# A change to a kernel

A Trainium2 kernel in raw Bass. Each change is traced through the code before it is run; then its result is given, and at the end why.

## The inputs

From the reference program:

~~~python
D_MODEL = 1024
BATCH = 1
SEQ = 256
DEPTH = 1
GDN_HEADS = 8
GDN_DK = 128
GDN_DV = 128
GDN_CONV = 4
CHUNK = 64
SC_WIDTH = D_MODEL
SC_CONV = 3
D_FF_RAW = (8 * D_MODEL + 2) // 3
D_FF = (D_FF_RAW + 255) // 256 * 256
EPS = 1e-6
N_MOD = 6
QK_W = GDN_HEADS * GDN_DK
V_W = GDN_HEADS * GDN_DV
QKV_W = 2 * QK_W + V_W
Q_OFF = 0
K_OFF = Q_OFF + QK_W
V_OFF = K_OFF + QK_W
Z_OFF = V_OFF + V_W
A_OFF = Z_OFF + V_W
BETA_OFF = A_OFF + GDN_HEADS
SCB_OFF = BETA_OFF + GDN_HEADS
SCC_OFF = SCB_OFF + SC_WIDTH
SCX_OFF = SCC_OFF + SC_WIDTH
GA_OFF = SCX_OFF + SC_WIDTH
GB_OFF = GA_OFF + D_MODEL
IN_COLS = GB_OFF + D_MODEL
DEPTH_2 = 2
N_MIXERS = 2
N_GLA = (DEPTH_2 + 1) // 2
N_MLA = DEPTH_2 // 2
GLA_HEADS = 4
GLA_DK = D_MODEL // 2 // GLA_HEADS
GLA_DV = D_MODEL // GLA_HEADS
GLA_GATE_RANK = 16
GLA_TAU = 16.0
GLA_CHUNK = 64
MLA_HEADS = 8
MLA_NOPE = 128
MLA_ROPE = 64
MLA_VDIM = 128
MLA_Q_RANK = 384
MLA_KV_RANK = 256
ROPE_THETA = 10000.0
Q_BLOCK = 128
def setup_inputs(seed=0):
    out = dict(first_inputs(seed))
    for name, value in second_inputs(seed + 1).items():
        if name != "x":
            out[name + "_2"] = value
    return out
def setup_inputs(seed=0):
    import zlib
    import numpy as np
    out = dict(_drawn_inputs(seed))
    spreads = {}
    factors = {'norm1_w': 5.473,
     'gdn_norm_w': 8.0,
     'norm2_w': 8.0,
     'norm_mix_2': 2.739,
     'norm_ffn_2': 3.241,
     'gla_g_out_2': 5.718,
     'mla_g_q_2': 8.0,
     'mla_g_kv_2': 8.0,
     'final_norm_2': 2.864}
    for name, (base, spread) in spreads.items():
        noise = np.random.default_rng([zlib.crc32(name.encode()), seed]).standard_normal(out[name].shape)
        drawn = base * np.exp(spread * noise) if base else spread * noise
        out[name] = jnp.asarray(drawn.astype(out[name].dtype))
    for name, factor in factors.items():
        out[name] = (out[name] * factor).astype(out[name].dtype)
    return out
~~~

## The kernel

This version passes the check below. Parts that the changes do not touch are left out, as marked.

~~~python
from contextlib import ExitStack
import numpy as np
import concourse.bass as bass
from concourse import mybir
F32 = mybir.dt.float32
F32R = mybir.dt.float32r
I32 = mybir.dt.int32
ALU = mybir.AluOpType
ACT = mybir.ActivationFunctionType
AX_X = mybir.AxisListType.X
P = 128
EPS = 1e-6
LOG_EXP = "natural_log_exp_and_others"
CHUNK = 64
LEVELS = 6
# ... lines 16 to 45 left out
class SplitStream:
    SLOTS = 4
# ... lines 48 to 72 left out
def program(nc, a, out):
    x, c1, c2, pos = a["x"], a["c"], a["c_2"], a["positions_2"]
    SEQ, D = x.shape[1:]
    KB = D // P
    NT = SEQ // P
    NCH = SEQ // CHUNK
    H1 = a["gdn_a_log"].shape[1]
# ... lines 80 to 97 left out
    ADA = 512
    T = SEQ
    ctx = ExitStack()
    with ctx:
        S = Signals(ctx, nc)
# ... lines 103 to 109 left out
        SLOT = KB * P
# ... lines 111 to 115 left out
        w_raw = sb("w_raw", [P, SplitStream.SLOTS, SLOT])
# ... lines 117 to 123 left out
        ada_w = sb("ada_w", [P, 2, KB // 2, ADA])
# ... lines 125 to 146 left out
        cact = sb("cact", [P, 2 * KB + 1, 47])
# ... lines 148 to 244 left out
        att_l = piece((NT, LEVELS, CHUNK))
# ... lines 246 to 278 left out
        acc3 = piece((3, ADA))
# ... lines 280 to 293 left out
        Stream.slots_filled, Stream.slot_user, Stream.blocks, SplitStream.pieces, SplitStream.last_piece = {}, {}, 0, 0, {}
        st_h1 = SplitStream(H1, 9, slots=3)
        st_p = SplitStream(1, 3 * KB, slots=3)
        PA, O1 = KB, 2 * KB
        for at in range(SplitStream.RINGS, 2 * HALF):
            Stream.slot_user[at] = st_p.end
        st_f1, st_d1 = SplitStream(FB // 2, 4), SplitStream(KB // 2, 8)
        st_h2 = SplitStream(H2, 6, slots=3)
# ... lines 302 to 304 left out
        st_f2, st_d2 = SplitStream(FB // 2, 4), SplitStream(KB // 2, 8)
        for at in H1_SLOTS:
            Stream.slot_user[at] = st_f2.end
        LAT = SplitStream.RINGS
        st_lat = Stream(1, 1, LAT, wide=6)
        LAT_PARTS = [(f"landed{LAT}", range(0, 2)), ("lat_landed1", range(2, 5)), ("lat_landed2", range(5, KB))]
# ... lines 311 to 314 left out
        st_f3, st_d3 = SplitStream(FB // 2, 4), SplitStream(KB // 2, 8)
# ... lines 316 to 320 left out
        SPREAD1 = [2, 6, 10, 0, 8] + [4, 2] * (LEVELS - 1) + [2] + [2] * 6 + [0]
# ... lines 322 to 336 left out
        def steps(ap):
            return ap.rearrange("p (k n) -> p k n", n=ADA)
        early = [ada_w[:, :].rearrange("p a k n -> p (a k) n")] + \
                [steps(ring[:, H1_SLOTS.start * SLOT:H1_SLOTS.start * SLOT + KB * ADA])] + \
                [steps(scratch[:, early_at:early_at + KB * ADA])] + \
                [steps(big[:, KB:3 * KB, :].rearrange("p b t -> p (b t)"))]
        A_HEAD = 1
        A_FFN1 = A_HEAD + H1
# ... lines 345 to 349 left out
        MAC_HEAD = 1
        MAC_FFN1 = MAC_HEAD + KB * (H1 - 1) + 1
        ACC_HEAD = 1 + H1 // 2
# ... lines 353 to 361 left out
        MOD_UNIT = len(early) - A_HEAD
        def row_of(k):
            return slice(k % 4 * 32, k % 4 * 32 + 32)
        acc2 = evac_wide.rearrange("p b t -> p (b t)")[:, 0:4 * T].rearrange("p (n a) -> p n a", a=ADA)
        acc4 = big[:, 2 * KB:3 * KB, :].rearrange("p b t -> p (b t)").rearrange("p (n a) -> p n a", a=ADA)
# ... lines 367 to 375 left out
        def _(sp):
            def ada_source(u):
                n = u + MOD_UNIT
                if isinstance(u, int) and n < 12:
                    return a["w_ada"][0], n * ADA
                if n < 16:
                    return a["w_ada_f"], (n - 12) * ADA
                return a["ada_w_2"][(n - 16) // 12], (n - 16) % 12 * ADA
            def load_ada(u, w=None, col=None, halves=(0, 1)):
                if w is None:
                    w, col = ada_source(u)
                for h in halves:
                    sp.wait_ge(S("ada_used"), 2 * u + h - 1)
                    rows = w[h * D // 2:(h + 1) * D // 2, bass.ds(col, ADA)].rearrange("(k p) n -> p k n", p=P)
                    sp.dma_start(ada_w[:, h], rows).then_inc(S(f"ada_landed{h}"), 16)
            def load_block(st, i, j, src):
                sp.dma_start(src[0], src[1]).then_inc(S(f"landed{st.slots[j]}"), 16)
            def stream(st, src, extra=None, used=lambda j: j):
# ... lines 394 to 399 left out
                with sp.Fori(1, st.n) as i:
# ... lines 401 to 403 left out
            def split_stream(st, src, parts, extra=None, follows=False, between=None, until=1):
                def load(i, j):
                    ks, s = parts[j % len(parts)], j % st.slots
                    dst = w_raw[:, s, 0:len(ks) * P].rearrange("p (k n) -> p k n", n=P)
# ... lines 408 to 429 left out
                if until < st.n:
                    with sp.Fori(until, st.n) as i:
# ... lines 432 to 457 left out
            for m, dst in enumerate(early):
                sp.dma_start(dst, kview(a["w_ada"][0])[:, :, m * ADA:(m + 1) * ADA]).then_inc(S(f"early{m}"), 16)
            def load_tables():
# ... lines 461 to 463 left out
                sp.dma_start(wab[:, :, :], kview(w_in)[:, :, AB_OFF:AB_OFF + 2 * H1]).then_inc(S("rows_landed"), 16)
                sp.dma_start(head_rows[:, 0, :], a["gdn_dt_bias"].broadcast_to([P, H1])).then_inc(S("rows_landed"), 16)
                sp.dma_start(head_rows[:, 1, :], a["gdn_a_log"].broadcast_to([P, H1])).then_inc(S("rows_landed"), 16)
                sp.dma_start(pos_i[:, :], pos.rearrange("a (n p) -> (a n) p", p=P)).then_inc(S("rows_landed"), 16)
            wv = kview(w_in)
            def ada1(i, j):
                if isinstance(i, int):
                    if j == st_h1.per - 1:
                        load_ada(A_HEAD)
                elif j == 4:
                    load_ada(A_HEAD + i, a["w_ada"][0], len(early) * ADA + i * ADA)
# ... lines 475 to 483 left out
            sp.wait_ge(S("head_out"), H1)
# ... lines 485 to 495 left out
            def load_latents(part):
                name, ks = LAT_PARTS[part]
                ks = slice(ks.start, ks.stop)
                if part == 0:
                    sp.wait_ge(S("gemm_done"), st_lat.free[0])
                sp.dma_start(slot(LAT, KB, MLA_COLS)[:, ks, :], kview(a["mla_w_in_2"][0])[:, ks, :]).then_inc(S(name), 16)
# ... lines 502 to 535 left out
        def _(pool):
# ... lines 537 to 555 left out
            pool.memset(cact[:, :, :], 0.0).then_inc(S("ident"), 1)
# ... lines 557 to 561 left out
            for g in range(1, 4):
                n += 1
                pool.wait_ge(S("const"), n)
                pool.tensor_tensor(row_sel[:, :], row_pick[:, 0, 0:16] if g == 1 else row_sel[:, :], row_pick[:, g, 0:16], ALU.add)                    .then_inc(S("const"), 1)
# ... lines 566 to 568 left out
            pool.memset(cact[:, 2 * KB, 31:32], 1.0).then_inc(S("ident"), 1)
            for l in range(LEVELS):
# ... lines 571 to 589 left out
                                   pattern=[[CHUNK, 2], [0, pat]], channel_multiplier=-1).then_inc(S("const"), 1)
                n += 1
            pool.wait_ge(S("const"), n)
            pool.wait_ge(S("ident"), 1)
            pool.tensor_tensor(strict[:, :], halves[:, 0, :], halves[:, 1, :], ALU.add).then_inc(S("const"), 1)
            for l in range(2, LEVELS):
                n += 1
                pool.wait_ge(S("const"), n)
                pool.tensor_tensor(strict[:, :], strict[:, :], halves[:, l, :], ALU.add).then_inc(S("const"), 1)
# ... lines 599 to 604 stand in the diff
                pe.wait_ge(S("ada_mac"), mac)
                for q in range(ADA // P):
                    mm = pe.matmul(ADA_BANK[:, q * 16:q * 16 + 16], ada_acc[:, q * P:(q + 1) * P], row_sel[:, :], start=True, stop=True)
                mm.then_inc(S("ada_sum"), 1)
            def unit_sum(mac, dst=ADA_BANK[:, 0:4], accs=(ada_acc,)):
                pe.wait_ge(S("ada_mac"), mac)
                for n, acc in enumerate(accs):
                    for q in range(ADA // P):
                        mm = pe.matmul(dst[:, 4 * n + q:4 * n + q + 1], acc[:, q * P:(q + 1) * P], ones[:, 0:1], start=True, stop=True)
                mm.then_inc(S("ada_sum"), 1)
            def acc_rows(accs, row0, mac, first=False):
                pe.wait_ge(S("ada_mac"), mac)
                for g, acc in enumerate(accs):
                    row = row0 + g
                    mm = pe.matmul(ADA_BANK[row_of(g), :], cact[:, 2 * KB, row:row + 32], acc, start=first, stop=True, skip_group_check=True)
                mm.then_inc(S("ada_rows"), 1)
            def ada_half(w, c0, row, h, first):
                for k in range(h * KB // 2, (h + 1) * KB // 2):
                    mm = pe.matmul(ADA_BANK[row_of(k), :], cact[:, c0 + k, row:row + 32], w[:, k % 4, :], start=first and h == 0, stop=h == 1,
                                   skip_group_check=True)
                return mm
            def ada_rows(u, c0, row, h, first=False):
                pe.wait_ge(S(f"ada_landed{h}"), 16 * u)
                ada_half(ada_w[:, h], c0, row, h, first).then_inc(S("ada_used"), 1)
# ... lines 629 to 657 left out
            def split_product(st, i, j, acc, x_parts, ks, kb, ready=None, part=None):
                x_high, x_low = x_parts if isinstance(x_parts, tuple) else (x_parts[:, :, 0, :], x_parts[:, :, 1, :])
                hi, lo = (w[:, j % st.slots, :].rearrange("p (k n) -> p k n", n=P) for w in (w_high, w_low))
                for n, k in enumerate(ks):
# ... lines 662 to 667 left out
                    cols = acc[:, 0:x_high.shape[-1]]
# ... lines 669 to 671 left out
                    if n == len(ks) - 1:
                        mm.then_inc(S("gemm_done"), 1)
            def ffn(n, st_f, st_d, mac, n_up, n_down, lone=False):
                m = FFN_OF[n]
                parts_made = LOW_OF[n] * KB
                def hidden(i, unit=None, up4=False):
                    first = isinstance(i, int) and i == 0
                    for j in range(4):
# ... lines 680 to 688 left out
                        if unit is not None and j == 2:
                            unit_sum(mac + KB * (unit + 1), accs=[acc4[:, 0] if lone else ada_acc])
                        if up4 and j == 2:
                            acc_rows([acc4[:, u] for u in range(4)], 0, mac + KB * 4, first=True)
                if n_down:
                    hidden(0)
                    if lone:
                        hidden(1)
                        hidden(2, unit=0)
                    with pe.Fori(3 if lone else 1, 8) as i:
                        hidden(i)
                    hidden(8, up4=True)
                    with pe.Fori(9, st_f.n) as i:
                        hidden(i)
                else:
                    for i in range(2):
                        hidden(i)
                    with pe.Fori(1, n_up) as p:
# ... lines 707 to 709 left out
                    with pe.Fori(2 * n_up + 1, st_f.n) as i:
                        hidden(i)
                pe.wait_ge(S("evacuated"), st_d.block0 + 3 - 2)
                def output(i, last=False, down4=False):
                    for j in range(8):
# ... lines 715 to 722 left out
                        if down4 and j == 2:
                            acc_rows([ada_acc[:, :]] + [acc4[:, u] for u in range(3)], 4, mac + KB * 8)
                        if down4 and j == 5:
                            ada_sum(mac + KB * 8 + 1)
                with pe.Fori(0, st_d.n - 1) as i:
# ... lines 728 to 757 left out
            for m in range(len(early)):
                pe.wait_ge(S(f"early{m}"), 16)
                for h in range(2):
                    mm = ada_half(early[m][:, h * KB // 2:(h + 1) * KB // 2, :], 0, m, h, m == 0)
                    if m == 0:
                        mm.then_inc(S("ada_used"), 1)
# ... lines 764 to 766 left out
            mm.then_inc(S("ada_rows"), 1)
            pe.wait_ge(S("ident"), 4)
            ada_sum(1)
            def gates_low(between):
# ... lines 771 to 777 left out
                for n in range(NT):
                    for k in range(KB):
                        if k % 2 == 0:
                            between(2)
                        mm = pe.matmul(bank[3][:, n * 2 * H1:(n + 1) * 2 * H1], hT[:, k, n * P:(n + 1) * P], wab[:, k, :],
                                       start=k == 0, stop=k == KB - 1)
                mm.then_inc(S("gates_done"), 1)
            def head_sums():
# ... lines 786 to 788 left out
                for n in range(NT):
                    pe.matmul(bank[4][:, n * H1:(n + 1) * H1], causal[:, :], g[:, n, :], start=True, stop=True)
                    pe.matmul(bank[4][:, (NT + n) * H1:(NT + n + 1) * H1], chunk_ones[:, :], g[:, n, :], start=True, stop=True)
                    for c in range(2):
                        k = 2 * NT + 2 * n + c
                        mm = pe.matmul(bank[4][:, k * H1:(k + 1) * H1], chunk_rows[:, c, :], g[:, n, :], start=True, stop=True)
                mm.then_inc(S("gates_done"), 1)
            def head1(i, gemm, chain):
                at, step = [0], [0]
                def some(n):
                    for _ in range(n):
                        j, k = divmod(at[0], KB)
                        if gemm:
# ... lines 802 to 805 left out
                        elif j < KB:
                            if k == 0:
                                pe.wait_ge(S("short"), 7 * H1)
# ... lines 809 to 827 left out
                if n > 1 and n % 2 or n == H1:
                    u = (n - 1) // 2 * 2 - 1
                    acc_rows([acc2[:, 0], acc2[:, 1]] if n < H1 else [acc2[:, 0]], u if n < H1 else H1 - 1, MAC_HEAD + KB * (n - 1))
                products()
                pe.wait_ge(S("hcur"), n)
                for t in range(NT):
                    mm = pe.matmul(bank[4][:, tok[t]], hcur[:, t:t + 1].broadcast_to([P, P]), causal[:, :], start=True, stop=True)
# ... lines 835 to 850 left out
                for l in range(1, LEVELS):
# ... lines 852 to 857 left out
                    if not gemm and l == 2:
                        ada_sum(MAC_FFN1)
                    pe.wait_ge(S("xs"), 5 * (n - 1) + l)
                    for t in range(NT):
                        if l < LEVELS - 1:
# ... lines 863 to 898 left out
            head1(0, True, False)
            pe.wait_ge(S("pos"), 2)
            for h in range(2):
                ada_rows(A_HEAD, 0, 0, h, first=True)
            for i in range(1, H1):
                head1(i, True, True)
            head1(H1, False, True)
            pe.wait_ge(S("evacuated"), st_p.done(0, PA - 1) + 3)
            pe.wait_ge(S("part_low"), 2)
            for j in range(2):
                split_product(st_p, 0, PA + j, bank[j], h1_parts, IN_PARTS[0], KB, part=range(H1 - 1))
            pe.wait_ge(S("mod_ready"), 3)
            pe.wait_ge(S("part_low"), 3)
            for j in range(KB):
                pe.wait_ge(S("evacuated"), st_p.done(0, PA + j) + 3 - 2)
                split_product(st_p, 0, PA + j, bank[j % 2], h1_parts, IN_PARTS[0], KB, part=[H1 - 1] if j < 2 else None)
# ... lines 915 to 921 left out
            for h in range(2):
                ada_rows(A_GLA, KB, 0, h, first=True)
# ... lines 924 to 936 left out
            def head2(i, gemm, chain):
                at = [0]
                def products(n):
                    for _ in range(n):
                        if gemm:
# ... lines 942 to 959 left out
                out_order = [(j, k) for ks in (early, late) for j in range(6) for k in ks] + [(j, k) for j in (6, 7) for k in range(KB - DV2)]
# ... lines 961 to 1190 left out
        def _(act):
# ... lines 1192 to 1205 left out
            def high(st, i, j, parts, free=None):
# ... lines 1207 to 1212 left out
                act.activation(w_high[:, s, 0:m], w_raw[:, s, 0:m], ACT.Copy).then_inc(S("rounded"), 1)
            act.sem_inc(S("o_rn"), 1)
            act.sem_inc(S("lat_sq"), 1)
            act.sem_inc(S("evacuated"), 3)
            act.sem_inc(S("norm_free"), 1)
            act.wait_ge(S("c_turned"), 1)
            act.wait_ge(S("ident"), 3)
            act.activation(cact[:, 0:2 * KB, 31], bank[2][:, 0:2 * KB], ACT.Silu).then_inc(S("c_ready"), 1)
# ... lines 1221 to 1299 left out
            def head1(i, gemm, last=False):
# ... lines 1301 to 1326 left out
                for ch in range(NCH - 1):
                    t, r = ch // 2, slice(ch % 2 * CHUNK, ch % 2 * CHUNK + CHUNK)
                    act.activation(kdec[r, ch, :], bank[6][r, t * P:(t + 1) * P], ACT.Copy, scale=hcur[r, 8 + t:9 + t]).then_inc(S("tok_copied"), 1)
                for l in range(1, LEVELS):
# ... lines 1331 to 1333 left out
                    if not gemm and l == 2:
                        act.wait_ge(S("gemm_done"), st_h1.end)
                        act.wait_ge(S("head_out"), H1 - 1)
                        act.activation(h1_parts[:, 0:H1 - 1, 0, :], oall[:, 0:H1 - 1, :], ACT.Copy).then_inc(S("part_high"), 1)
# ... lines 1338 to 1367 left out
            def x_high(n, f, shift_sec):
                act.wait_ge(S("o_added"), 4 + FFN_OF[n] * KB + f + 1)
                if f == 0:
                    shift = mod[:, shift_sec * KB:(shift_sec + 1) * KB].rearrange("p (k a) -> p k a", a=1)
                    act.wait_ge(S("nscale"), n + 2)
                    act.activation(xs_parts[:, :, 0, T:TW], shift.broadcast_to([P, KB, TW - T]), ACT.Copy).then_inc(S("shift_high"), 1)
# ... lines 1374 to 1504 left out
            def head2(i, gemm, chain, last=False):
                at = [0]
                def copies(step):
                    while gemm and at[0] < 6 and ready_step2[at[0]] <= step:
# ... lines 1509 to 1530 left out
                if not gemm:
                    high(st_f2, 0, 0, IN_PARTS, free=st_h2.end)
                copies(6)
                if gemm:
# ... lines 1535 to 1541 left out
            with act.Fori(1, H2 - 1) as i:
# ... lines 1543 to 1592 left out
            act.sem_inc(S("evacuated"), 1)
# ... lines 1594 to 1635 left out
            with act.Fori(0, st_h3.n - 1) as i:
# ... lines 1637 to 1661 left out
        def _(dve):
            def ada_copy(b, used, by="ada_used"):
# ... lines 1664 to 1666 left out
                dve.tensor_copy(ada_acc[:, :], ADA_BANK[:, :]).then_inc(S("ada_mac"), 1)
            def ada_unit(u, c0, mac, ks, acc=ada_acc[:, :], sums=None):
                for k in ks:
                    w = ada_w[:, k // 4, k % 4, :]
                    c = cact[:, c0 + k, 31:32]
                    if k % 4 == 0:
                        dve.wait_ge(S(f"ada_landed{k // 4}"), 16 * u)
                    if k == 0:
                        if sums is not None:
                            dve.wait_ge(S("ada_sum"), sums)
                        dve.tensor_scalar(acc, w, c, None, ALU.mult).then_inc(S("ada_mac"), 1)
                    else:
                        dve.wait_ge(S("ada_mac"), mac + k)
                        dve.scalar_tensor_tensor(acc, w, c, acc, ALU.mult, ALU.add).then_inc(S("ada_mac"), 1)
                    if k % 4 == 3:
                        dve.wait_ge(S("ada_mac"), mac + k + 1)
                        dve.sem_inc(S("ada_used"), 1)
            def unit_bias(u, sums, src=ADA_BANK[:, 0:4], n=1):
                dve.wait_ge(S("ada_sum"), sums)
                cols = bass.ds(4 * (u + MOD_UNIT), 4 * n)
                dve.tensor_tensor(mod[:, cols], src, bias_cols[:, cols], ALU.add).then_inc(S("mod_ready"), 1)
            def ada_bias(b, row, n, unit):
                dve.wait_ge(S("ada_sum"), b + 1)
                dst, bias = (w[:, 4 * unit:4 * unit + 4 * n].rearrange("p (r q) -> p q r", q=4) for w in (mod, bias_cols))
                sums = ADA_BANK[:, 0:64].rearrange("p (q r) -> p q r", q=4)[:, :, row:row + n]
                dve.tensor_tensor(dst, sums, bias, ALU.add).then_inc(S("mod_ready"), 1)
            def low(st, i, j, parts):
                m, s = len(parts[j % len(parts)]) * P, j % st.slots
                dve.wait_ge(S("rounded"), st.piece(i, j))
                dve.tensor_tensor(w_low[:, s, 0:m], w_raw[:, s, 0:m], w_high[:, s, 0:m].bitcast(F32), ALU.subtract)\
                   .then_inc(S("split"), 1)
            def norm_cols_scaled(n, w_cols, sc_col):
                dve.wait_ge(S("nscale"), n + 1)
                dve.wait_ge(S("h_scaled"), KB * n + 1)
                dve.scalar_tensor_tensor(nscale[:, :], mod[:, sc_col:sc_col + KB], 1.0, w_cols, ALU.add, ALU.mult)\
# ... lines 1702 to 1706 left out
            def x_low(n, f, shift_sec):
                dve.wait_ge(S("h_ready"), KB * n + f + 1)
                if f == 0:
                    shift = mod[:, shift_sec * KB:(shift_sec + 1) * KB].rearrange("p (k a) -> p k a", a=1).broadcast_to([P, KB, TW - T])
# ... lines 1711 to 1714 left out
            def h_low(n, f, parts):
                col = NORMS[n][1] - KB + f
                dve.wait_ge(S("h_ready"), KB * n + f + 1)
                dve.scalar_tensor_tensor(parts[:, f, 1, :], hT[:, f, :], mod[:, col:col + 1], parts[:, f, 0, :].bitcast(F32), ALU.add, ALU.subtract)\
# ... lines 1719 to 1725 left out
            dve.sem_inc(S("nscale"), 1)
            dve.sem_inc(S("mixed"), 2)
            dve.sem_inc(S("o_added"), 4)
            dve.sem_inc(S("d_added"), 2)
            dve.wait_ge(S("c_ready"), 3)
            dve.wait_ge(S("ada_rows"), 1)
# ... lines 1732 to 1751 left out
            def short_conv(i):
# ... lines 1753 to 1756 left out
                for k in range(TAPS2):
# ... lines 1758 to 1761 left out
                    else:
                        dve.scalar_tensor_tensor(scv, scx_pad[:, k:k + T], w, scv, ALU.mult, ALU.add).then_inc(S("short"), 1)
# ... lines 1764 to 1768 left out
            def convolve(i, k):
# ... lines 1770 to 1773 left out
                for b in range(3):
# ... lines 1775 to 1777 left out
                    else:
                        dve.wait_ge(S("conv"), 12 * i + 3 * k + b - 3 + 1)
                        dve.scalar_tensor_tensor(conv[:, b, :], qkv_pad[:, b, k:k + T], w, conv[:, b, :], ALU.mult, ALU.add)\
# ... lines 1781 to 1787 left out
            ps = bank[3][:, 0:NT * 2 * H1].rearrange("p (n k h) -> p n k h", n=NT, k=2)
            for n in range(NT):
                dve.tensor_tensor(ab_in[:, n, 0, :], ps[:, n, 0, :], head_rows[:, 0, :], ALU.add).then_inc(S("ab_part"), 1)
            dve.wait_ge(S("ab_part"), NT)
            dve.sem_inc(S("ab_copied"), 1)
            dve.tensor_copy(ab_in[:, :, 1, :], ps[:, :, 1, :]).then_inc(S("ab_copied"), 1)
            dve.wait_ge(S("ab_act"), 4)
            dve.scalar_tensor_tensor(ab_t[:, 0], ab_in[:, :, 0, :], 0.0, ab_t[:, 2], ALU.max, ALU.add).then_inc(S("ab_part"), 1)
# ... lines 1796 to 1802 left out
            dve.tensor_scalar(ab_t[:, 1], ab_t[:, 3], 1.0, None, ALU.add).then_inc(S("ab_part"), 1)
# ... lines 1804 to 1810 left out
            sums = bank[4][:, 0:8 * H1].rearrange("p (k h) -> p k h", h=H1)
            dve.tensor_copy(hvt[:, 4:4 + NT, :], sums[:, 0:NT, :]).then_inc(S("hv"), 1)
            dve.wait_ge(S("hv"), 3)
            dve.tensor_copy(hvt[:, 10:10 + NCH, :], sums[:, 2 * NT:2 * NT + NCH, :]).then_inc(S("ab_part"), 1)
            dve.wait_ge(S("ab_part"), 2 * NT + 3)
            dve.tensor_tensor(hvt[:, 8:8 + NT, :], sums[:, NT:2 * NT, :], hvt[:, 4:4 + NT, :], ALU.subtract).then_inc(S("hv"), 1)
            dve.wait_ge(S("hv_act"), 3)
            dve.wait_ge(S("hv"), 4)
            low(st_h1, 1, 0, IN_PARTS)
            short_conv(0)
            low(st_h1, 1, 1, IN_PARTS)
# ... lines 1822 to 1828 stand in the diff
                    if gemm:
# ... lines 1830 to 1838 stand in the diff
                dve.wait_ge(S("gb_done"), n)
                for t in range(NT):
                    dve.tensor_scalar(dec[:, t, :], bank[4][:, t * P:(t + 1) * P], hcur[:, 4 + t:5 + t], 0.0, ALU.subtract, ALU.min)\
                       .then_inc(S("dec_in"), 1)
                low1(3)
                dve.wait_ge(S("qk_rn"), 2 * n)
                dve.scalar_tensor_tensor(kq[:, 1, :], act3[:, 0, :], float(P) ** -0.5, rn2[:, 0, :], ALU.mult, ALU.mult).then_inc(S("kq_ready"), 1)
                dve.tensor_tensor(kq[:, 0, :], act3[:, 1, :], rn2[:, 1, :], ALU.mult).then_inc(S("kq_ready"), 1)
                dve.wait_ge(S("dec"), 2 * n - 1)
                for dst, mask in ((qkdec, causal), (ldec, strict)):
                    both = mask[:, :].rearrange("p (a b) -> p a b", a=1).broadcast_to([P, NT, P])
# ... lines 1850 to 1858 left out
                for t in range(NT):
                    dve.tensor_tensor(LTm[:, :, t, :], LT[:, t:t + 1, :].broadcast_to([P, LEVELS, P]), halves[:, :, :], ALU.mult)\
# ... lines 1861 to 1863 left out
                idb = ident[:, :].rearrange("p (a b) -> p a b", a=1).broadcast_to([P, NT, P])
                dve.tensor_tensor(inv[:, 1], idb, LTm[:, 0], ALU.subtract).then_inc(S("inv"), 1)
                dve.wait_ge(S("x_done"), 6 * c + 1)
                dve.scalar_tensor_tensor(inv[:, 0], bank[3][:, 0:NT * P].rearrange("p (t c) -> p t c", t=NT), -1.0, idb, ALU.mult, ALU.add)\
# ... lines 1868 to 1871 left out
                for l in range(1, LEVELS):
                    dve.wait_ge(S("y_done"), 5 * c + l)
                    dve.wait_ge(S("inv"), 7 * c + l + 1)
                    part_of = slice(0, 2) if l < LEVELS - 1 else slice(1, 2)
                    flat = inv[:, part_of].rearrange("p a t c -> p (a t c)")
                    dve.tensor_tensor(flat, flat, bank[4][:, 2 * P * part_of.start:], ALU.subtract).then_inc(S("inv"), 1)
                    if gemm and l <= TAPS1:
                        convolve(i, l - 1)
                    if l < LEVELS - 1:
                        low1(l + 4)
                    elif gemm and not last:
                        low(st_h1, i + 1, 0, IN_PARTS)
                    else:
                        low(st_p, 0, 0 if gemm else 9, IN_PARTS)
                    if not gemm and l in (3, 4):
                        at = slice(0, 4) if l == 3 else slice(4, H1 - 1)
# ... lines 1888 to 1895 stand in the diff
                    dve.tensor_scalar(vnew[r, t, :], bank[3][r, t * P:(t + 1) * P], hcur[r, 2 + t:3 + t], None, ALU.mult).then_inc(S("vnew"), 1)
# ... lines 1897 to 1910 stand in the diff
                    short_conv(i)
                if gemm and not last:
                    low(st_h1, i + 1, 1, IN_PARTS)
                else:
                    low(st_p, 0, 1 if gemm else 10, IN_PARTS)
                dve.wait_ge(S("o_rn"), 2 * n + 1)
                dve.scalar_tensor_tensor(onrm, bank[6][:, 0:T], vec_cols[:, V_GN:V_GN + 1], o_rn, ALU.mult, ALU.mult).then_inc(S("o_norm"), 1)
                dve.wait_ge(S("o_norm"), n)
                dve.wait_ge(S("silu"), 2 * n)
                if not gemm:
                    dve.tensor_tensor(h1_parts[:, c, 0, :], part(oall, c), onrm, ALU.mult).then_inc(S("part_high"), 1)
                dve.tensor_tensor(part(oall, c), part(oall, c), onrm, ALU.mult).then_inc(S("head_out"), 1)
                if not gemm:
                    dve.wait_ge(S("part_high"), 2)
                    dve.wait_ge(S("head_out"), H1)
# ... lines 1926 to 1934 stand in the diff
            dve.wait_ge(S("evacuated"), st_p.done(0, PA - 1) + 3)
            dve.tensor_tensor(hT[:, :, :], hT[:, :, :], gates[:, KB:2 * KB, :], ALU.mult).then_inc(S("gated"), 1)
            dve.wait_ge(S("gated"), 1)
            def mix_low(j):
                dve.wait_ge(S("part_high"), 2 + j + 1)
                dve.tensor_tensor(h_parts[:, j, 1, :], hT[:, j, :], h_parts[:, j, 0, :].bitcast(F32), ALU.subtract).then_inc(S("part_low"), 1)
            for j in range(KB):
                dve.wait_ge(S("evacuated"), st_p.done(0, PA + j) + 3)
                dve.tensor_tensor(evac[:, j % 2, :], evac[:, j % 2, :], gates[:, j, :], ALU.mult).then_inc(S("gated"), 1)
                dve.wait_ge(S("gated"), j + 2)
                dve.tensor_tensor(hT[:, j, :], hT[:, j, :], evac[:, j % 2, :], ALU.add).then_inc(S("mix_ready"), 1)
                dve.wait_ge(S("mix_ready"), j + 1)
                dve.sem_inc(S("mixed"), 1)
# ... lines 1948 to 1954 left out
            def angles():
# ... lines 1956 to 1962 left out
                for dst, src, scalar, op0, in1, op1 in (
                        (turns, angle, 1 / TWO_PI, ALU.mult, ROUND, ALU.add), (turns, turns, ROUND, ALU.subtract, None, None),
                        (sin_t, turns, -6.25, ALU.mult, angle, ALU.add), (sin_t, turns, -17 / 512, ALU.mult, sin_t, ALU.add),
                        (sin_t, turns, -(TWO_PI - 6.25 - 17 / 512), ALU.mult, sin_t, ALU.add), (sin_t, sin_t, PI, ALU.min, -PI, ALU.max),
                        (cos_t, sin_t, TWO_PI / 4, ALU.add, None, None), (turns, cos_t, np.pi, ALU.is_gt, -TWO_PI, ALU.mult),
                        (cos_t, turns, 0.0, ALU.add, cos_t, ALU.add), (cos_t, cos_t, PI, ALU.min, -PI, ALU.max)):
# ... lines 1969 to 1977 left out
            def add_blocks():
                norm_cols_scaled(1, *norm_cols(1))
                for f in range(KB):
                    if f < KB - 1:
                        dve.wait_ge(S("evacuated"), st_p.done(0, O1 + f) + 3)
                        dve.tensor_tensor(xT[:, f, :], xT[:, f, :], evac[:, f % 4, :], ALU.add).then_inc(S("o_added"), 1)
                    else:
                        dve.wait_ge(S("gemm_done"), st_p.done(0, O1 + f))
                        dve.scalar_tensor_tensor(xT[:, f, :], bank[f % 2][:, 0:T], mod[:, 2 * KB + f:2 * KB + f + 1], xT[:, f, :], ALU.mult, ALU.add)\
                           .then_inc(S("o_added"), 1)
                    dve.wait_ge(S("o_added"), 4 + f + 1)
                    if f == KB - 1:
                        dve.sem_inc(S("evacuated"), 1)
# ... lines 1991 to 1997 left out
            def add_down(st, first, gate, units=None):
                def blocks(i, last=False):
                    for j in range(8):
# ... lines 2001 to 2005 left out
                        if j % 4 == 3:
                            b = j // 4
                            f = slice(2 * i + b, 2 * i + b + 1) if last else bass.ds(2 * i + b, 1)
                            if last and b:
                                col = gate + KB - 1
                                dve.wait_ge(S("gemm_done"), st.done(i, j))
                                dve.scalar_tensor_tensor(xT[:, KB - 1, :], DOWN[b][:, 0:T], mod[:, col:col + 1], xT[:, KB - 1, :], ALU.mult, ALU.add)\
                                   .then_inc(S("d_added"), 1)
                            else:
                                dve.wait_ge(S("evacuated"), st.done(i, j) + 3)
                                dve.tensor_tensor(xT[:, f, :], xT[:, f, :], evac[:, b, :], ALU.add).then_inc(S("d_added"), 1)
                            dve.wait_ge(S("d_added"), first + 2 * i + b + 1)
                            if last and b:
                                dve.sem_inc(S("evacuated"), 4)
# ... lines 2020 to 2026 left out
                        if units and last and j == 4:
                            ada_copy(units.sums + units.lone, units.accs + 2, "ada_rows")
                with dve.Fori(0, st.n - 1) as i:
                    blocks(i)
                blocks(st.n - 1, last=True)
            def add_pairs(st, accs, first, gate, n, shift_sec):
                for j in range(KB):
                    if j < KB - 1:
                        dve.wait_ge(S("evacuated"), st.done(0, j) + 3)
                        dve.tensor_tensor(xT[:, j, :], xT[:, j, :], evac[:, j % 4, :], ALU.add).then_inc(S("o_added"), 1)
                    else:
# ... lines 2038 to 2040 left out
                        dve.scalar_tensor_tensor(xT[:, j, :], accs[j // 2][:, j % 2 * T:(j % 2 + 1) * T], mod[:, col:col + 1], xT[:, j, :],
                                                 ALU.mult, ALU.add).then_inc(S("o_added"), 1)
                    dve.wait_ge(S("o_added"), first + j + 1)
                    if j == KB - 1:
                        dve.sem_inc(S("evacuated"), 1)
# ... lines 2046 to 2048 left out
            class Units:
                def __init__(self, first, up, down, c_first, mac, sums, accs=0, lone=0):
                    self.lone = lone
                    self.first, self.up, self.down, self.c_first, self.mac, self.sums, self.accs = first, up, down, c_first, mac, sums, accs
                def some(self, n, ks, acc=None):
                    c0 = 0 if isinstance(n, int) and n < self.c_first else KB
                    if self.down:
                        if acc is None:
                            acc = acc4[:, n, :] if n < 4 else ada_acc[:, :]
                        if ks[0] == 0 and self.lone and isinstance(n, int) and n == 1:
                            self.bias(0)
                        if ks[0] == 0 and not isinstance(n, int):
                            dve.wait_ge(S("ada_rows"), self.accs + 1)
                        ada_unit(self.first + n, c0, self.mac + KB * n, ks, acc=acc)
                        return
                    if ks[0] == 0 and n:
                        self.bias(n - 1)
                    ada_unit(self.first + n, c0, self.mac + KB * n, ks, sums=self.sums + n)
                def bias(self, n):
                    unit_bias(self.first + n, self.sums + n + 1)
            def ffn(n, st_f, st_d, units):
# ... lines 2070 to 2075 left out
                def hidden(i, last=False, unit=None, half=0):
                    for q in range(2):
# ... lines 2078 to 2086 left out
                        scale = rstd_wide[:, :].rearrange("p (a t) -> p a t", a=1).broadcast_to([P, 2, TW])
# ... lines 2088 to 2092 left out
                        dve.wait_ge(S("silu"), 2 * H1 + first + 2 * i + q + 1)
                        dve.scalar_tensor_tensor(prod, up[:, 0:T], up[:, T:T + 1], prod, ALU.add, ALU.mult).then_inc(S("ffn_act"), 1)
                        if last and q == 0 and not units.down:
                            units.bias(units.up - 1)
                        if unit is not None:
                            units.some(unit, [4 * half + 2 * q, 4 * half + 2 * q + 1])
# ... lines 2099 to 2101 left out
                for i in range(2 * units.up):
                    hidden(i, unit=i // 2, half=i % 2)
                if 2 * units.up < st_f.n - 1:
                    with dve.Fori(2 * units.up, st_f.n - 1) as i:
# ... lines 2106 to 2108 left out
                dve.sem_inc(S("h_scaled"), KB)
# ... lines 2110 to 2115 left out
            for f in range(KB):
                dve.wait_ge(S("norm_sq"), 3 * KB + f + 1)
                dve.tensor_scalar(xT[:, f, :], xT[:, f, :], mod[:, 6 * KB + f:6 * KB + f + 1], None, ALU.add).then_inc(S("h_ready"), 1)
# ... lines 2119 to 2132 left out
            for l in range(LEVELS):
# ... lines 2134 to 2140 left out
            dve.wait_ge(S("segment"), 4 + LEVELS)
            dve.tensor_tensor_scan(gb.rearrange("p h t -> p (h t)"), segment, gl_m.rearrange("p h t -> p (h t)"), 0.0, ALU.mult, ALU.add)\
# ... lines 2143 to 2148 left out
            def decays(n):
# ... lines 2150 to 2152 left out
                for l in range(LEVELS):
                    b = 1 << l
                    v = cum.rearrange("p (n h b) -> p n h b", h=2, b=b)
                    ref = v[:, :, 0, b - 1:b].broadcast_to([P, T // (2 * b), b])
# ... lines 2157 to 2160 left out
                dve.tensor_tensor(expo[:, 6 * T:7 * T].rearrange("p (n k) -> p n k", k=CHUNK), v[:, :, CHUNK - 1:CHUNK].broadcast_to([P, NCH, CHUNK]), v,
                                  ALU.subtract).then_inc(S("expo"), 1)
            def head2(i, gemm=True, last=False):
# ... lines 2164 to 2169 left out
                for l in range(LEVELS):
# ... lines 2171 to 2178 left out
                if gemm:
                    low(st_h2, i, 3, IN_PARTS)
                    low(st_h2, i, 4, IN_PARTS)
                if not gemm:
# ... lines 2183 to 2185 left out
                for ch in range(1, NCH - 1):
                    dve.wait_ge(S("state2"), 3 * c + ch)
                    if ch == 2:
                        dve.wait_ge(S("kv_done"), 3 * c + 3)
                    kept = cum[:, (ch + 1) * CHUNK - 1:(ch + 1) * CHUNK]
                    dve.scalar_tensor_tensor(states[:, ch, :], states[:, ch - 1, :], kept, bank[6][:, (ch % 2) * T:(ch % 2 + 1) * T], ALU.mult, ALU.add)\
                       .then_inc(S("state2"), 1)
                dve.wait_ge(S("att_done"), n)
                for t in range(NT):
                    dve.tensor_copy(qk_col[:, t:t + 1], bank[3 + t][:, 2 * T - 1:2 * T]).then_inc(S("att_l"), 1)
                    dve.tensor_tensor(att_l[:, t], bank[3 + t][:, 0:LEVELS * CHUNK].rearrange("p (l k) -> p l k", l=LEVELS), halves_c, ALU.mult)\
# ... lines 2197 to 2200 left out
                for l in range(LEVELS):
# ... lines 2202 to 2204 left out
                    dve.tensor_tensor(v, v, att_l[:, :, l, :].rearrange("p t (n b) -> p t n b", b=b), ALU.add).then_inc(S("att"), 1)
                if gemm:
                    low(st_h2, i, 5, IN_PARTS)
                if not gemm:
                    ada_bias(SUM_GLA, 0, A_FFN2 - A_GLA, A_GLA + MOD_UNIT)
                if gemm and not last:
                    low(st_h2, i + 1, 0, IN_PARTS)
                    low(st_h2, i + 1, 1, IN_PARTS)
                if gemm:
                    dve.wait_ge(S("att"), 8 * n)
                    decays(i + 1)
                if not gemm:
# ... lines 2217 to 2225 left out
                if gemm and not last:
                    low(st_h2, i + 1, 2, IN_PARTS)
            decays(1)
            with dve.Fori(1, H2 - 1) as i:
                head2(i)
            head2(H2 - 1, last=True)
            head2(H2, gemm=False)
# ... lines 2233 to 2237 left out
            for name, ks in LAT_PARTS:
                dve.wait_ge(S(name), 16)
                for k in ks:
# ... lines 2241 to 2243 left out
                    else:
                        dve.wait_ge(S("lat_shift"), k)
                        dve.scalar_tensor_tensor(lat_shift[:, :], wl[:, k, :], c, lat_shift[:, :], ALU.mult, ALU.add).then_inc(S("lat_shift"), 1)
            dve.sem_inc(S("h_scaled"), KB)
# ... lines 2248 to 2252 left out
            def rotate_keys(e):
# ... lines 2254 to 2258 left out
                dve.tensor_tensor(k_rot[:, :, e, ROPE // 2:ROPE], k_rot_u[:, e, 2], k_rot_u[:, e, 3], ALU.add).then_inc(S("k_rot"), 1)
            def ada3(n):
                ada_unit(A_MLA + n, KB, MAC_MLA + KB * n, range(KB), acc=acc3[:, n])
# ... lines 2262 to 2270 left out
            def rotate_queries(i):
                dve.wait_ge(S("q_raw"), i + 1)
                v = q_raw.rearrange("p t e (f two) -> p t e f two", two=2)
                for q, (part_, table) in enumerate(((0, cos_t), (1, sin_t), (0, sin_t), (1, cos_t))):
                    both = table[:, :, :].rearrange("p t (a f) -> p t a f", a=1).broadcast_to([P, NT, 2, ROPE // 2])
# ... lines 2276 to 2278 left out
                dve.tensor_tensor(q_rot[:, :, :, ROPE // 2:ROPE], q_rot_u[:, 2], q_rot_u[:, 3], ALU.add).then_inc(S("q_rot"), 1)
            def softmax(i):
                for e in range(2):
                    dve.wait_ge(S("score3"), 2 * i + e + 1)
                    dve.tensor_tensor(sc3[:, e, :], bank[5 + e][:, 0:3 * P], neg3.rearrange("p a b -> p (a b)"), ALU.add).then_inc(S("sc3"), 1)
# ... lines 2284 to 2324 left out
~~~

## The check

Each version is built for the chip and then run in the instruction-level simulator with its race detector on. The run must end, and the outputs must be finite and agree with the reference within bounds. A version can fail by a data race, a semaphore race, a deadlock, NaN or inf, wrong values, a read of memory that it has not written, or a refusal by the build. The simulator fills memory that was never written with NaN and refuses most reads of bytes that still belong to an earlier tile.

## Change 1, to the kernel above

~~~diff
--- before.py
+++ after.py
@@ -599,6 +599,28 @@
             n += 1
             pool.wait_ge(S("const"), n)
             pool.tensor_tensor(causal[:, :], strict[:, :], ident[:, :], ALU.add).then_inc(S("masks"), 1)
+            term = w_raw[:, SplitStream.SLOTS - 1, 0:ADA]
+            for i in range(1, H1):
+                u, c = A_HEAD + i, i - 1
+                acc, mac = acc2[:, c % 2], MAC_HEAD + KB * c
+                if i >= 3:
+                    pool.wait_ge(S("ada_rows"), 1 + (i - 1) // 2)
+                for k in range(KB):
+                    w = ada_w[:, k // 4, k % 4, :]
+                    factor = cact[:, k, 31:32].broadcast_to([P, ADA])
+                    if k == 0:
+                        pool.wait_ge(S("ada_landed0"), 16 * u)
+                        pool.wait_ge(S("ada_landed1"), 16 * u)
+                    if k == 0:
+                        pool.tensor_tensor(acc, w, factor, ALU.mult).then_inc(S("ada_mac"), 1)
+                    else:
+                        pool.wait_ge(S("ada_mac"), mac + k)
+                        pool.tensor_tensor(term, w, factor, ALU.mult).then_inc(S("ada_term"), 1)
+                        pool.wait_ge(S("ada_term"), (KB - 1) * c + k)
+                        pool.tensor_tensor(acc, acc, term, ALU.add).then_inc(S("ada_mac"), 1)
+                    if k % 4 == 3:
+                        pool.wait_ge(S("ada_mac"), mac + k + 1)
+                        pool.sem_inc(S("ada_used"), 1)
         @block.tensor
         def _(pe):
             def ada_sum(mac):
@@ -1822,7 +1844,7 @@
             def decay_rows(c):
                 dve.tensor_copy(hcur, part(hv, c)).then_inc(S("hcur"), 1)
                 dve.wait_ge(S("hcur"), c + 1)
-            def head1(i, gemm, last=False, acc=0):
+            def head1(i, gemm, last=False):
                 n = i
                 c = i - 1
                 def low1(j):
@@ -1830,9 +1852,6 @@
                         low(st_h1, i, j, IN_PARTS)
                     else:
                         low(st_p, 0, j, IN_PARTS)
-                def unit(*ks):
-                    if gemm:
-                        ada_unit(A_HEAD + i, 0, MAC_HEAD + KB * c, ks, acc=acc2[:, acc])
                 low1(2)
                 if not gemm:
                     ada_copy(1, ACC_HEAD, "ada_rows")
@@ -1888,8 +1907,6 @@
                         dve.wait_ge(S("part_high"), 1)
                         dve.tensor_tensor(h1_parts[:, at, 1, :], oall[:, at, :], h1_parts[:, at, 0, :].bitcast(F32), ALU.subtract)\
                            .then_inc(S("part_low"), 1)
-                    if l >= LEVELS - 2:
-                        unit(l - LEVELS + 2)
                 for ch in range(NCH):
                     t, r = ch // 2, slice(ch % 2 * CHUNK, ch % 2 * CHUNK + CHUNK)
                     dve.wait_ge(S("v_done"), 4 * c + ch + 1)
@@ -1897,14 +1914,12 @@
                     if not gemm and ch == 0:
                         ada_bias(1, 0, H1, len(early))
                     if ch < NCH - 1:
-                        unit(2 + 2 * ch)
                         dve.wait_ge(S("s_done"), 3 * c + ch + 1)
                         if ch == 0:
                             dve.tensor_copy(state, bank[4][:, 0:P]).then_inc(S("state"), 1)
                         else:
                             dve.wait_ge(S("state"), 3 * c + ch)
                             dve.scalar_tensor_tensor(state, state, hcur[:, 10 + ch:11 + ch], bank[4][:, 0:P], ALU.mult, ALU.add).then_inc(S("state"), 1)
-                        unit(3 + 2 * ch)
                 if gemm:
                     dve.wait_ge(S("vnew"), 4 * n)
                     decay_rows(i)
@@ -1926,9 +1941,8 @@
                     dve.tensor_tensor(h1_parts[:, c, 1, :], part(oall, c), h1_parts[:, c, 0, :].bitcast(F32), ALU.subtract)\
                        .then_inc(S("part_low"), 1)
             decay_rows(0)
-            with dve.Fori(0, H1 // 2 - 1) as p:
-                head1(2 * p + 1, True)
-                head1(2 * p + 2, True, acc=1)
+            with dve.Fori(1, H1 - 1) as i:
+                head1(i, True)
             head1(H1 - 1, True, last=True)
             head1(H1, False)
             dve.wait_ge(S("gates"), 2)
~~~

### Trace

1. Hunks in order.
 - Pool hunk: after `masks`, seven units (i = 1..7). Each reads `ada_w` and `cact[:, k, 31:32]`, writes `acc2[:, c % 2]` and `term = w_raw[:, 3, 0:512]`, waits on `ada_landed0/1`, `ada_rows` (only for i >= 3), `ada_mac` and a new `ada_term`, and increments `ada_mac`, `ada_term` and `ada_used`.
 - Vector hunks: `head1` loses `acc` and `unit`, with the calls after l = 4, 5 and around the chunk steps.
 - Loop hunk: the paired loop p = 0..2 becomes `Fori(1, H1 - 1)`.

2. Loop trips. The old loop ran heads 1,2 / 3,4 / 5,6, then `head1(7)` and `head1(8, False)`. The new one runs i = 1..6, then 7 and 8. The old `unit` acted only under `gemm`, so it covered i = 1..7, which matches `range(1, H1)` with H1 = 8. The Vector work per head is otherwise unchanged.

3. Who raises `ada_mac` before Pool? MAC_HEAD = 1, and the base value comes from the Vector copy of the early rows. If Pool's k = 0 came first, the count would be ambiguous. Pool unit 1 waits `ada_landed0 >= 32`. That load (u = 2) waits `ada_used >= 3`. Early matmuls give 2; the third comes from PE's `ada_rows(A_HEAD, ...)`, which follows `ada_sum(1)` and its `pe.wait_ge(S("ada_mac"), mac)` with mac = 1 on the same queue. So the Vector increment precedes Pool's first one.

4. Counts of `ada_mac`. Unit 1: k = 0 makes 2; k = 1 waits 1+1 = 2 and its add makes 3; k = 7 waits 8 and makes 9. Unit 4 (c = 3): mac = 25, ends at 33. Unit 7 (c = 6): mac = 49, ends at 57. PE's `acc_rows` waits 17, 33, 49 and 57 at n = 3, 5, 7 and 8. MAC_FFN1 = 1 + 56 + 1 = 58 leaves one for the copy `ada_copy(1, ACC_HEAD, "ada_rows")`. ACC_HEAD = 5 is the fourth head `acc_rows` after the early one, hence after 57. No other increment falls among Pool's.

5. Counts of `ada_term`. Seven per unit: unit 1 k = 1 waits 1, k = 7 waits 7; unit 4 waits 22..28; unit 7 ends at 49. Each wait names exactly the product just issued, and Pool alone raises it.

6. Hazards inside Pool. The Trainium skill (GPSIMD Engine Reference) says consecutive Pool instructions are not a barrier between cores. Is any reuse left to program order? The add waits for its product. The next product overwrites `term` only after `ada_mac >= mac + k`, the previous add's completion. `acc` read by the add is covered by the same wait. At a unit change, k = 3 and k = 7 each wait `mac + k + 1`, so everything is finished before `sem_inc(S("ada_used"))`.

7. Refill of `ada_w`. After PE's unit `ada_used` = 4. Pool unit u = 2 raises it to 5 and 6; the load of u = 3 waits 2·3−1 = 5 for half 0 and 6 for half 1. Unit u = 5 raises to 11 and 12; the load of u = 6 waits 11 and 12. Unit u = 8 ends at 18; u = 9 (A_FFN1) waits 17 and 18. Could Pool's up-front wait on both halves stall the loader? Both halves of u need only `ada_used` up to 2u, supplied by unit u−1, so no cycle. Each wait 16·u is met by exactly u loads, because load u+1 needs Pool's own half-release.

8. Reuse of `acc2`. PE reads both halves at n = 3, 5, 7 and half 0 at n = 8. Pool waits `1 + (i - 1) // 2`: i = 3 and 4 → 2, i = 5 and 6 → 3, i = 7 → 4. `ada_rows` is 1 after early, then 2, 3, 4 after n = 3, 5, 7. Unit 3 therefore follows the read of units 1 and 2, unit 5 that of 3 and 4, and unit 7 that of 5 and 6.

9. Deadlock through the loader? `load_ada(A_HEAD + i, ...)` at j = 4 of head i blocks SP. At i = 4 it waits 9 and 10, Pool unit i = 3, which waits PE n = 3. PE's head 3 needs the nine weight pieces of head 3, all issued by SP before head 4. At i = 6 it waits unit 5, needing PE n = 5, again behind pieces already issued. PE n = 5 waits 33, units 3 and 4, which need only `ada_rows` 2. The graph advances.

10. Is Pool too early for `acc2`'s storage? It is a view of `evac_wide`. The u = 2 load sits at piece (1, 4) of a three-slot stream, whose slot 1 was held by (1, 1), split by Vector just before `decay_rows(0)`. The slot-wait text is left out. During the loop, `acc2[:, 0]` already stayed live through all of head 2 in the passing version, so a repeated body could not have used those bytes.

11. Who else uses `term`'s bytes? `st_h1` and `st_p` have `slots=3`, with `s = j % st.slots` giving 0..2; slot 3 starts with `st_f1` at four slots. SP runs in order: it passes the st_p pieces first. The later ones wait for splits that Vector makes after `ada_copy(1, ACC_HEAD, "ada_rows")`, which needs PE head 8's `acc_rows`, which waited 57, the last add that reads `term`. `term` is 512 of SLOT = 1024 columns, written before each read. Lines that might place something else in slot 3 are not printed.

12. `cact` column 31 is written by the Silu with `c_ready`. Pool reaches it only through SP and the PE products that used that column. The exact PE wait is left out, yet Vector's copy, which waited `c_ready >= 3`, also precedes Pool by step 3.

13. Operands. All are SBUF tensors, multiply and add, with a step-0 broadcast of one column; no PSUM operand is given to Pool. The views of `ada_w` and `acc2` are those Vector used. The legality of a broadcast input has the printed precedent `hcur[...].broadcast_to`, though for PE; nothing in the Trainium skill forbids it for Pool.

14. Waits removed from Vector: `ada_landed`, `ada_mac` and the release. Did neighbours lean on them? The state update has `wait_ge(S("state"), 3 * c + ch)`. `decay_rows(i)` overwrites `hcur` after `wait_ge(S("vnew"), 4 * n)`; the fourth `vnew` is later in the strict FIFO than the last state update, and the Trainium skill (VectorE: DVE Perf Modes) says the next op does not start until the pipe empties. `short_conv` waits on its own count. The write-after-read stays ordered.

15. Arithmetic: product then add in fp32, in the same k order, over the same eight blocks, so values agree.

16. Weighing: no fault followed from the printed lines. The riskiest access is Pool's `term` in slot 3 of `w_raw`, closed by `slots=3` on both concurrent streams and, before the next ones, by Vector's `ada_rows` wait ahead of the later st_p splits. Next is the reuse of `acc2`, closed by the `ada_rows` waits. The forecast is a pass, with remaining doubt in the hidden uses of slot 3 and `evac_wide`.

Verdict before the run: it passes the check (chance of passing: 86 in 100).

### Result

The version passed the check. It also gave the right result on a Trainium2 chip.

## Why change 1 passed

A near version failed with a semaphore race:

~~~text
SemaphoreRace: Pool (I-1099) increments semaphore 111:ada_used from 4 to 5 and is not ordered after SP (I-13939)'s wait for it >= 4, which can be met by PE (I-1714) (incremented it to 4) and also by this update: on hardware the wait may pass after either.
~~~

From that version to this one:

~~~diff
--- before.py
+++ after.py
@@ -609,6 +609,7 @@
                     w = ada_w[:, k // 4, k % 4, :]
                     factor = cact[:, k, 31:32].broadcast_to([P, ADA])
-                    if k % 4 == 0:
-                        pool.wait_ge(S(f"ada_landed{k // 4}"), 16 * u)
+                    if k == 0:
+                        pool.wait_ge(S("ada_landed0"), 16 * u)
+                        pool.wait_ge(S("ada_landed1"), 16 * u)
                     if k == 0:
                         pool.tensor_tensor(acc, w, factor, ALU.mult).then_inc(S("ada_mac"), 1)
~~~

The easiest place to break is the shared count `ada_used`. SP loads unit u = 2 with `sp.wait_ge(S("ada_used"), 2 * u + h - 1)`: 3 for half 0, 4 for half 1. PE makes 3 and 4 in `ada_rows(A_HEAD, ...)`, and Pool makes 5 after k = 3.

In the near version Pool waited for `ada_landed0` alone before k = 0 to 3. Half 0 needs only the value 3. Nothing then put Pool's increment after SP's wait for 4 or after PE's fourth increment, so either PE's fourth increment or Pool's could meet it. The message names exactly that: Pool 4 to 5, SP's wait for >= 4, PE's increment to 4.

Here `pool.wait_ge(S("ada_landed1"), 16 * u)` stands at k == 0. Half 1 is loaded only after SP has passed its wait for 4, so both of Pool's increments follow it. The same holds for later units: the waits for 2u - 1 and 2u precede increments 2u + 1 and 2u + 2.

The rule, from the message, is that an increment which could also meet a wait must be ordered after that wait or after the increments that the wait counted.

The earlier kernel released from Vector inside `head1`, after `low1(8)` at l = 4. That call waits for the rounding of piece 8, which SP issues after the `load_ada` at j = 4; that this is what ordered the release is inferred, since some of these lines are left out.

The trace in hindsight. The forecast was right, but its reasons are partial. Step 7 counted the releases correctly (3 and 4 by PE, 5 and 6 by Pool, u = 3 waiting for 5 and 6) and tested the early wait on both halves only for a stall. It never asked whether Pool's 5 could meet SP's wait for 4, which is what `ada_landed1` at k == 0 prevents.

Step 14 is false in "the next op does not start until the pipe empties": the Vector page adds that an op not held starts earlier. The ordering there rests on `dve.wait_ge(S("vnew"), 4 * n)`.

Steps 10, 11 and 12 leaned on left-out lines. The simulator and chip runs showed no fault from slot 3, `evac_wide` or Pool's broadcast operand.

To carry over. When buffer releases move to another engine on a semaphore that several engines raise, check that each new increment comes after every loader wait it could also meet, or after the increments that the wait counted. A landing wait on one half of the buffer orders only the loader waits that stand before the load of that half.
